# A change to a kernel

A Trainium2 kernel in raw Bass. Each change is traced through the code before it is run; then its result is given, and at the end why.

## The inputs

From the reference program:

~~~python
D_MODEL = 1024
BATCH = 1
SEQ = 1024
DEPTH = 2
DEC_BATCH = 8
DEC_SEQ = 1
PAST_LEN = 1024
PAGE_SIZE = 128
N_A = DEPTH // 2
N_B = DEPTH - N_A
M_HEADS = 4
M_DK = 128
M_DV = 256
M_CHUNK = 64
M_IN = 2 * M_HEADS * M_DK + 2 * M_HEADS * M_DV + 2 * M_HEADS
D_FF = 2816
CONV_W = 3
MLA_HEADS = 16
Q_LORA = 384
KV_LORA = 256
QK_NOPE = 64
QK_ROPE = 32
V_HEAD = 64
ROPE_THETA = 10000.0
Q_BLOCK = 128
ATT_SCALE = (QK_NOPE + QK_ROPE) ** -0.5
EPS = 1e-6
kernel_name = 'yoco_mlstm_mla_convffn_adaln_step'
~~~

The reference program's inputs, by name, type and shape:

~~~text
x_prompt: float32 [1, 1024, 1024]
x_sample: float32 [8, 1, 1024]
state_mlstm_C: float32 [1, 8, 4, 128, 256]
state_mlstm_n: float32 [1, 8, 4, 128]
state_mlstm_m: float32 [1, 8, 4]
state_conv: float32 [2, 8, 2, 2816]
cache_ckv: float32 [80, 128, 256]
cache_kpe: float32 [80, 128, 32]
page_table: int32 [8, 8]
c_prompt: float32 [1, 1024]
c_sample: float32 [8, 1024]
g_norm1: float32 [2, 1024]
g_norm2: float32 [2, 1024]
w_ada: float32 [2, 1024, 6144]
b_ada: float32 [2, 6144]
w_up: float32 [2, 1024, 5632]
w_conv: float32 [2, 3, 2816]
b_conv: float32 [2, 2816]
w_down: float32 [2, 2816, 1024]
w_m_in: float32 [1, 1024, 3080]
b_m_gates: float32 [1, 8]
g_m_head: float32 [1, 4, 256]
w_m_out: float32 [1, 1024, 1024]
g_kv_in: float32 [1024]
w_ada_kv: float32 [1024, 2048]
b_ada_kv: float32 [2048]
w_dkv: float32 [1024, 288]
g_kv: float32 [256]
w_uk: float32 [256, 16, 64]
w_uv: float32 [256, 16, 64]
w_dq: float32 [1, 1024, 384]
g_q: float32 [1, 384]
w_uq: float32 [1, 384, 1536]
w_o: float32 [1, 1024, 1024]
g_final: float32 [1024]
~~~

## The kernel

This version passes the check below. Parts that the changes do not touch are left out, as marked.

~~~python
from contextlib import ExitStack, contextmanager
import concourse.bass as bass
from concourse import mybir
F32 = mybir.dt.float32
F32R = mybir.dt.float32r
I32 = mybir.dt.int32
ALU = mybir.AluOpType
ACT = mybir.ActivationFunctionType
AX = mybir.AxisListType
P = 128
D = 1024
KT = D // P
SEQ = 1024
NS = 8
NT = SEQ + NS
# ... lines 16 to 18 left out
DV = 256
NCK = SEQ // P
NF = 2816 // P
EPS = 1e-6
MH = 16
KVL = 256
ATT_SCALE = float(64 + 32) ** -0.5
SH1, SC1, GT1, SH2, SC2, GT2 = 0, 8, 16, 24, 32, 40
MODL = 48
SHKV, SCKV = 96, 104
NMOD = 112
# ... lines 30 to 36 left out
U_DQ = U_DKV + 3
U_PAIR = U_DQ + 3
UPP = 6
U_FF1 = U_PAIR + 4 * UPP
# ... lines 41 to 43 left out
T_HEAD, TPH = 3, 22
T_N1 = T_HEAD + HEADS * TPH
T_FF0 = T_N1 + 1
TPF = 12
FF_FILLS = 4 + 10 * TPF + 8
T_N2 = T_FF0 + FF_FILLS
T_DKV = T_N2 + 1
# ... lines 51 to 64 stand in the diff
    def done(self, ins):
        ins.then_inc(self.sem, 1)
        self.k += 1
    def sync(self):
        at = self.base + self.k
        self.eng.wait_ge(self.sem, at if self.i is None else self.i * self.per + at)
    def link(self, ins):
        self.done(ins)
        self.sync()
    @contextmanager
    def loop(self, start, end, per):
        self.base += self.k - start * per
        self.k, self.per = 0, per
        with self.eng.Fori(start, end) as i:
            self.i = i
            yield i
            assert self.k == per, (self.k, per)
        self.base += end * per
        self.k, self.i = 0, None
# ... lines 84 to 86 left out
def program(nc, t, ctx):
    def sem(name):
        return ctx.enter_context(nc.semaphore(name))
    ps = ctx.enter_context(nc.psum_tensor("ps", [P, 8, 512], F32))
# ... lines 91 to 94 left out
    def flat(T, n, off=0):
        o = 1536 * (T % 2) + off
        return psf[:, o:o + n]
    START, LIMIT = 16512, 229344
    class Region:
        def __init__(self, at):
            self.at = at
        def __call__(self, name, shape, dt=F32):
            n = 4
            for d in shape[1:]:
                n *= d
            n = (n + 31) // 32 * 32
            out = nc.alloc_sbuf_tensor_at(name, shape, dt, offset=self.at)
            self.at += n
            assert self.at <= LIMIT, (name, self.at, LIMIT)
            return out
    R = Region(START)
    x = R("x", [P, KT, NT])
    raw = [R(f"w_raw{j}", [P, KT, P]) for j in range(2)]
    hi = [R(f"w_hi{j}", [P, KT, P], F32R) for j in range(2)]
    lo = [R(f"w_lo{j}", [P, KT, P], F32R) for j in range(2)]
    araw = [R(f"ada_raw{j}", [P, KT, P]) for j in range(2)]
    mod = R("mod", [P, NMOD, NC9])
# ... lines 118 to 122 left out
    ident = R("ident", [P, P])
# ... lines 124 to 128 left out
    R = Region(BASE)
# ... lines 130 to 133 left out
    dm, p_ = R("decay", [P, NCK, P]), R("p_m", [P, SEQ])
    wk, qw = R("wk", [P, NCK, P]), R("qw", [P, SEQ])
    R.at = o_pair
# ... lines 137 to 159 left out
    Q = Region(o_pair)
    g_, li, lf, m_ = (Q(n, [HEADS, NT]) for n in ("gate_g", "gate_li", "gate_lf", "gate_m"))
    Q = Region(o_hs)
    t3 = Q("gate_cols", [96, SEQ])
    rows = Q("gate_rows", [HEADS, 3, NT])
    Q = Region(o_bc + 4128)
    b_ = Q("gate_b", [HEADS, NT])
    Q = Region(o_bc + 8256)
    reset = Q("gate_reset", [HEADS, SEQ])
    nb = lambda t_, k, n=SEQ: t_[:, k * n:(k + 1) * n]
    M = dict(hnh=hnh_m, hnl=hnl_m, qT=nbuf_m[:, 0:NT], kT=nbuf_m[:, NT:2 * NT],
# ... lines 171 to 177 left out
             act_per=22, dve_per=PER["dve_m"])
# ... lines 179 to 182 left out
    R = Region(LIMIT - 2 * 4 * KT * P)
    hi.append(R("w_hi2", [P, KT, P], F32R))
    lo.append(R("w_lo2", [P, KT, P], F32R))
    R = Region(o_va)
# ... lines 187 to 189 left out
    TOP = LIMIT - 2 * 4 * KT * P
    ada_rows.append(Region(TOP - 4096)("ada_rows_f", [NC9, 2, 512]))
    def ffn_buffers(n):
        R = Region(BASE)
# ... lines 194 to 211 left out
    R = Region(BASE)
    B1 = dict(F0, sq=R("norm_squares_f0", [P, 2, SEQ]), acc=R("norm_sum_f0", [P, NT]))
    R = Region(BASE)
    L = {}
    L["ckh"], L["ckl"] = R("ck_head", [P, 2, NT], F32R), R("ck_rest", [P, 2, NT], F32R)
    L["cos"], L["sin"] = R("cos", [P, NT]), R("sin", [P, NT])
    o_kpr = R.at
    L["kpr"] = R("k_rot", [P, NT])
    L["cks"], L["kps"] = R("ck_samples", [P, 2, NS]), R("k_rot_samples", [32, NS])
    qsn, qsp = R("q_samples", [64, MH, NS]), R("q_rot_samples", [32, MH, NS])
# ... lines 222 to 229 left out
    assert R.at <= TOP, (R.at, TOP)
# ... lines 231 to 233 left out
    BL = dict(hnh=hn_L[0], hnl=hn_L[1], acc=acc_l, rstd=rstd_l,
              sq=nbuf_l[:, 0:2048].rearrange("p (j n) -> p j n", j=2),
              xr=nbuf_l[:, 0:2048].rearrange("p (j n) -> p j n", j=2),
              hf=nbuf_l[:, 2048:4096].rearrange("p (j n) -> p j n", j=2))
    R = Region(o_L)
    sq_l = R("norm_squares_l", [P, 2, SEQ])
# ... lines 240 to 257 stand in the diff
    E = Region(BASE)
    sum_f1 = E("norm_sum_f1", [P, NT])
    early = [(E(f"pages_ckv{j}", [P, NCK, KVL]), E(f"pages_kpe{j}", [P, NCK, 32])) for j in range(2)]
    Z["pt"] = E("pages", [1, NS * NCK], I32)
    assert E.at <= o_kpr
# ... lines 263 to 265 left out
    Q = Region(o_L)
    Z["cT"] = [R("keys_c0", [P, 2, SEQ + 1]), Q("keys_c1", [P, 2, SEQ + 1])]
    Z["kT"] = [R("keys_rot0", [32, SEQ + 1]), Q("keys_rot1", [32, SEQ + 1])]
# ... lines 269 to 276 left out
    B3 = dict(F1, sq=Q("norm_squares_f1", [P, 2, SEQ]), acc=sum_f1)
# ... lines 278 to 291 left out
    w_split = sem("w_split")
# ... lines 293 to 299 left out
    full = sem("full")
# ... lines 301 to 307 left out
    x_done = sem("x_done")
# ... lines 309 to 339 left out
    latent_out = sem("latent_out")
    q_ready = sem("q_ready")
    nm_ready = sem("nm_ready")
# ... lines 343 to 348 stand in the diff
    z_pe = sem("z_pe")
    z_dve = sem("z_dve")
    z_qb = sem("z_qb")
# ... lines 352 to 360 left out
    free = [sem("free0"), sem("free1")]
    pt_full = [sem("pt_full0"), sem("pt_full1")]
    pt_copied = [sem("pt_copied0"), sem("pt_copied1")]
    kv_loaded = [sem(f"kv_loaded{j}") for j in range(4)]
    A = Steps(nc.scalar, act_step)
    def fl(eng, T, i=0, tper=0):
        eng.wait_ge(full, T + 1 + i * tper)
    def ev(eng, T, i=0, tper=0):
        eng.wait_ge(free[T % 2], T // 2 + 1 + i * (tper // 2))
# ... lines 370 to 379 stand in the diff
        pool, s = nc.gpsimd, ring(u + per)
        pool.wait_ge(w_loaded[u % 2], (u // 2 + 1) * 16 + i * (per // 2 * 16))
        if free_fill is not None:
            fl(pool, free_fill, i, tper)
        pool.tensor_tensor(hi[s][:, 0:n, :], raw[u % 2][:, 0:n, :],
                           ones[:, :].unsqueeze(1).to_broadcast([P, n, P]), ALU.mult).then_inc(w_head, 1)
        pool.wait_ge(w_head, u + 1 + i * per)
        pool.tensor_tensor(lo[s][:, 0:n, :], raw[u % 2][:, 0:n, :], hi[s][:, 0:n, :].bitcast(F32),
                           ALU.subtract).then_inc(w_split, 1)
    def ring(u):
        if u < U_FF0:
            return [0, 1, 0, 1, 0, 0, 1, 0, 3][0 if u == U_GATES else 1 + (u - U_HEAD) % UPH]
        return (u - U_FF0) % 3
    def load_ada(u, i=0, per=0):
        if not (isinstance(i, int) and u + i * per < 2):
            nc.sync.wait_ge(a_used, u - 1 + i * per)
        at = u + i * per
        nc.sync.dma_start(araw[u % 2][:, :, :], t["ada_units"][bass.ds(at, 1)]
                          .rearrange("a p k c -> p (a k) c")).then_inc(a_loaded[u % 2], 16)
    def pe_ada_units(g, parts, bank, i=0, per=0, before=None):
        pe = nc.tensor
        if 0 in parts and before is not None:
            pe.wait_ge(a_free, before + i * per)
        for a in parts:
            pe.wait_ge(a_loaded[a % 2], (2 * g + a // 2 + 1) * 16 + i * (per * 32))
# ... lines 405 to 419 left out
    def dve_ada(g, bank, i=0, per=0):
        dve = nc.vector
        dve.wait_ge(a_turned, g + 1 + i * per)
        at = 4 * g + i * (4 * per)
# ... lines 424 to 427 left out
    def products(out, wh, wl, xh, xl, cols, first, last):
        for p_, (w, v) in enumerate(((wh, xh), (wh, xl), (wl, xh))):
            for c, (a, b) in enumerate(cols):
                mm = nc.tensor.matmul(out(c), w, v[:, a:b], start=(first and p_ == 0),
                                      stop=(last and p_ == 2))
        return mm
    THIRDS = [(c * CH, (c + 1) * CH) for c in range(3)]
    def pe_up(u, i, per, T, tper, xh, xl, wait_k=None):
# ... lines 436 to 438 left out
        for kt in range(KT):
# ... lines 440 to 444 left out
    def pe_down(us, i, per, T, tper, tiles, tile_ready=None):
# ... lines 446 to 471 left out
    def act_squares(n, x_final, B):
        act = nc.scalar
        for k in range(KT):
            x_final(k)
            used = 6 * n + (0 if k < 2 else max(1, k - 2))
            if used:
                act.wait_ge(sq_used, used)
            act.activation(B["sq"][:, k % 2, :], x[:, k, 0:SEQ], ACT.Square).then_inc(sq_ready, 1)
        x_final(KT)
        act.activation(nsm[:, :, :], x[:, :, SEQ:NT], ACT.Square).then_inc(sq_ready, 1)
# ... lines 482 to 513 left out
        A.link(act.activation(dst, flat(T, NT), ACT.Ln, scale=1.0 / width, bias=eps[:, 0:1]))
        act.activation(dst, dst, ACT.Exp, scale=-0.5).then_inc(free[T % 2], 1)
    def dve_norm_out(n, T, gain, scale_tile, shift_tile, B, S, used=None, keep=False):
# ... lines 517 to 545 left out
    def act_norm_out(n, shift_tile, B, used=None):
# ... lines 547 to 582 left out
    def pool_ffn(U, T, last):
        fills = ff_units()
        for k in range(4):
            split_unit(U + k, 0, 0, last if k < 3 else T, 0)
        with nc.gpsimd.Fori(1, 11) as i:
            for k in range(6):
                split_unit(U + 4 + k - 6, i, 6, T + fills[4 + k - 3] - 12, 12)
        for k in range(2):
            split_unit(U + 64 + k, 0, 0, T + 9 * 12 + fills[4 + k + 3], 0)
# ... lines 592 to 673 left out
        per = 2 + 14 + 1
# ... lines 675 to 704 left out
        sp = nc.sync
# ... lines 706 to 757 left out
        used = [T_HEAD + f for f in (12 - TPH, -1, 0, 1, 3, 2, 10, 9)]
# ... lines 759 to 830 left out
        qT, kT, vT, va, p_, wk, qw, ca, hs = (M[n] for n in ("qT", "kT", "vT", "va", "p", "wk", "qw", "caug", "hs"))
# ... lines 832 to 905 left out
    def act_mlstm(M):
        act = nc.scalar
        act_rows(M)
        with A.loop(0, HEADS, M["act_per"]) as h:
# ... lines 910 to 921 left out
            for c in range(NCK):
                ins = act.activation(M["wk"][:, c, :], flat(T(4), P, c * P), ACT.Copy,
                                     scale=M["colh"][:, 1, c:c + 1])
# ... lines 925 to 929 left out
            for b in range(NS):
                ins = act.activation(M["cs"][:, b, :], M["cs"][:, b, :], ACT.Copy,
                                     scale=M["bc"][:, 1, SEQ + b:SEQ + b + 1])
# ... lines 933 to 938 left out
            for c in range(NCK):
# ... lines 940 to 943 left out
                A.link(act.activation(M["hs"][:, c, 0:DV], flat(T(9), DV, 512 * (c % 2)), ACT.Square,
                                      accum_out=M["hv"][:, 0, c:c + 1]))
# ... lines 946 to 956 left out
    def dve_mlstm(S, M):
# ... lines 958 to 960 left out
        with S.loop(0, HEADS, M["dve_per"]) as h:
# ... lines 962 to 967 left out
            for c in range(NCK):
                ins = dve.scalar_tensor_tensor(M["dm"][:, c, :], bc[:, 0, c * P:(c + 1) * P],
# ... lines 970 to 996 left out
            for g in range(2):
                dve.wait_ge(samp_pe, 2 + g + 4 * h)
                for b in range(4):
                    bb = 4 * g + b
                    ins = dve.scalar_tensor_tensor(cs[:, bb, :], flat(T(8), DV, b * DV),
# ... lines 1002 to 1056 left out
            for j in range(2):
# ... lines 1058 to 1062 left out
                dve.scalar_tensor_tensor(of[:, j, 0:SEQ], flat(T2, SEQ), M["ghl"][:, j:j + 1],
                                         M["so"][:, j, 0:SEQ], ALU.mult, ALU.mult)\
                   .then_inc(free[T2 % 2], 1)
                ev(dve, T2, h, TPH)
                S.sync()
                dve.sem_inc(of_ready, 1)
                dve.wait_ge(oh_ready, j + 1 + 2 * h)
                dve.tensor_tensor(M["ol"][:, j, :], M["of"][:, j, :], M["oh"][:, j, :].bitcast(F32),
                                  ALU.subtract).then_inc(hho_ready, 1)
                if j == 0:
                    dve_ada(G_HEAD + 2, 6, h, GPH)
            dve.sem_inc(head_free, 1)
# ... lines 1075 to 1101 stand in the diff
                pe_up(u + k, 0, 0, T + k, 0, B["hnh"], B["hnl"], 9 * n + 2 if k == 0 else None)
        pe = nc.tensor
        for r, T, sums in ((3, T_CKN, L["ck_sum"]), (4, T_QN, L["cq_sum"])):
            pe.wait_ge(ss_ready, r + 1)
            take(T)
            for a, b in SUMS:
                mm = pe.matmul(flat(T, b - a, a), ones[:, :], sums[:, a:b], start=True, stop=True)
            mm.then_inc(full, 1)
    def latent_squares(S, T, raw_, tiles, sums, two):
# ... lines 1111 to 1119 left out
        dve.sem_inc(ss_ready, 1)
    def latent_split(S, T, raw_, tiles, gcol, rstd, xh, xl, first):
# ... lines 1122 to 1130 left out
        dve.sem_inc(lat_split, 1)
    def act_latent_raw(T, raw_, tiles):
        act = nc.scalar
        for k in range(tiles):
            fl(act, T + k)
            act.activation(raw_[:, k, :].rearrange("p (c n) -> p c n", n=CH), slot(T + k), ACT.Copy)\
               .then_inc(free[(T + k) % 2], 1)
    def act_latent_head(T, raw_, tiles, rstd, xh, first):
        act = nc.scalar
        act_rstd(T, tiles * P, rstd)
        for k in range(tiles):
            act.wait_ge(lat_ready, first + k + 1)
            act.activation(xh[:, k, :], raw_[:, k, :], ACT.Copy).then_inc(lat_head, 1)
    def dve_latent(S, B, L):
        dve = nc.vector
        T = T_DKV + 2
        cos, sin, ta, tb = L["cos"], L["sin"], L["ta0"], L["tb0"]
# ... lines 1148 to 1150 left out
        dve.tensor_tensor(c3(tb[64:96, :]), slot(T)[96:128], c3(sin[96:128, :]), ALU.mult)\
           .then_inc(free[T % 2], 1)
# ... lines 1153 to 1156 left out
        dve_norm_out(3, T_N2, 2, MODL + SC1, MODL + SH1, B, S, T_DKV + 2, keep=True)
        dve.wait_ge(hn_ready, 9 * 4)
        latent_squares(S, T_DKV, L["ckr"], 2, L["ck_sum"], L["sqt"])
        latent_squares(S, T_DQ, L["cqr"], 3, L["cq_sum"], L["sqt"])
        latent_split(S, T_CKN, L["ckr"], 2, lambda k: gn[:, 5, k:k + 1], L["ck_sum"],
                     L["ckh"], L["ckl"], 0)
        S.link(dve.tensor_copy(L["cks"][:, :, :], L["ckr"][:, :, SEQ:NT]))
        dve.sem_inc(latent_out, 1)
        latent_split(S, T_QN, L["cqr"], 3, lambda k: gn[:, 5, 2 + k:3 + k], L["cq_sum"],
                     L["cqh"], L["cql"], 2)
    def pe_attention(L, N):
# ... lines 1168 to 1369 stand in the diff
            for g in range(NCK):
                page = sp.value_load(Z["pt"][0:1, bass.ds(b * NCK + g, 1)], min_val=0, max_val=t["n_phys"] - 1)
                sp.dma_start(Z["kc"][j][:, g, :], t["cache_ckv"][bass.ds(page, 1)]
# ... lines 1373 to 1386 stand in the diff
            load(j, j)
        with sp.Fori(1, NS // 4) as i:
            for j in range(4):
# ... lines 1390 to 1395 left out
    def pe_two_sequences(hp, i, Z):
        pe = nc.tensor
        for j in range(2):
# ... lines 1399 to 1401 left out
            for a in range(2):
# ... lines 1403 to 1407 left out
                mm.then_inc(full, 1)
            for g in range(NCK):
                mm = pe.transpose(flat(T(2), P, g * P)[0:32], kp[:, g, :], ident[:, :])
            mm.then_inc(full, 1)
# ... lines 1412 to 1464 left out
        for p_ in range(8):
# ... lines 1466 to 1478 left out
    def act_samples(Z):
# ... lines 1480 to 1482 left out
        with act.Fori(0, NS // 4) as i:
            for hp in range(2):
# ... lines 1485 to 1489 left out
                for j in range(2):
                    T = T_SAMP + 8 * hp + 6 + j
                    act.wait_ge(z_nm, 1 + j + 2 * hp + 4 * i)
                    act.activation(Z["pr"][j][:, :], flat(T, SEQ + 1)[0:MH], ACT.Exp, bias=Z["nm"][:, j:j + 1],
                                   accum_out=Z["rs"][:, j:j + 1]).then_inc(free[T % 2], 1)
# ... lines 1495 to 1514 left out
                    dve.tensor_reduce(Z["nm"][:, j:j + 1], flat(T, SEQ + 1)[0:MH], AX.X, ALU.max, negate=True)\
# ... lines 1516 to 1538 left out
            S.done(dve.tensor_copy(Z["at"][r, :, :], v[r, :, e, :]))
# ... lines 1540 to 1547 left out
    def _(sp):
        for dst, name in ((sc, "c"), (b_ada, "b_ada"), (gn, "gains"), (ident, "ident"), (cmask, "cmask"),
                          (reset, "reset"), (gf, "g_final"), (gh, "g_head"), (bg, "b_gates"), (m0, "state_m")):
# ... lines 1551 to 1557 left out
        for l, (n, F, U) in enumerate(((1, F0, U_FF0), (4, F1, U_FF1))):
# ... lines 1559 to 1567 left out
            if l == 0:
                sp.wait_ge(out_done, 64)
                sp.dma_start(L["cos"][:, :], t["cos"]).then_inc(tables_in, 16)
                sp.dma_start(L["sin"][:, :], t["sin"]).then_inc(tables_in, 16)
# ... lines 1572 to 1578 left out
    def _(pool):
        pool.wait_ge(ones_ready, 2)
        pool_sum_squares(0, B0)
        pool_mlstm()
        pool_sum_squares(1, B1)
        pool_ffn(U_FF0, T_FF0, T_N1 - 1)
# ... lines 1585 to 1591 stand in the diff
        act.wait_ge(s_const, 10 * 16)
        act.wait_ge(ones_ready, 2)
        act.activation(sc[:, :, :], sc[:, :, :], ACT.Silu).then_inc(silu_ready, 1)
        act_squares(0, x_in, B0)
# ... lines 1596 to 1598 left out
        act_squares(1, x_added(27), B1)
# ... lines 1600 to 1607 left out
        act_norm_out(3, MODL + SH1, BL, T_DKV + 2)
        act_latent_raw(T_DQ, L["cqr"], 3)
        act_latent_head(T_CKN, L["ckr"], 2, L["ck_sum"], L["ckh"], 0)
        act_latent_head(T_QN, L["cqr"], 3, L["cq_sum"], L["cqh"], 2)
        act.wait_ge(latent_out, 1)
        act.dma_start(t["ckv_out"], L["ckr"][:, :, :]).then_inc(out_done, 16)
        act.dma_start(t["kpe_out"], L["kpr"][64:96, :]).then_inc(out_done, 16)
        act.dma_start(N["amask"][:, :], t["amask"]).then_inc(tables_in, 16)
# ... lines 1616 to 1622 stand in the diff
        act_squares(4, x_added(226), F1)
        act_rstd(T_N4, D, F1["rstd"][:, :])
    @block.tensor
    def _(pe):
# ... lines 1627 to 1629 left out
        for g in range(G_HEAD):
            pe_ada_units(g, range(4), 6 + g % 2, before=g - 1 if g > 1 else None)
# ... lines 1632 to 1646 left out
    def _(dve):
        S = Steps(dve, dve_step)
# ... lines 1649 to 1683 left out
def kernel(**a):
# ... lines 1685 to 1723 left out
        for pp in range(2):
# ... lines 1725 to 1780 left out
    t["row_scratch"] = nc.dram_tensor("row_scratch", (4, 3, 1032), _mybir.dt.float32, kind="Internal").ap()
# ... lines 1782 to 1795 left out
~~~

## The check

Each version is built for the chip and then run in the instruction-level simulator with its race detector on. The run must end, and the outputs must be finite and agree with the reference within bounds. A version can fail by a data race, a semaphore race, a deadlock, NaN or inf, wrong values, a read of memory that it has not written, or a refusal by the build. The simulator fills memory that was never written with NaN and refuses most reads of bytes that still belong to an earlier tile.

## Change 1, to the kernel above

~~~diff
--- before.py
+++ after.py
@@ -51,14 +51,31 @@
 T_DQ = T_DKV + 3
 T_CKN = T_DQ + 3
 T_QN = T_CKN + 1
-T_PAIR, TPP, TP1 = T_QN + 1, 50, 21
-TQ, TR, TK, TV = range(4)
-T_SAMP = T_PAIR + 4 * TPP
+T_PAIR, PAIRS = T_QN + 1, 2 * 4
+TQ, TR, TK = range(3)
+T_SAMP = T_PAIR + PAIRS * 20 + 4 * KT
+def pair_fill(p, k):
+    return T_PAIR + 20 * p + KT * max(0, (p - 1) // 2) + k
+def wo_fill(i, m):
+    return T_PAIR + 20 * (2 * i + 2) + KT * i + (3 if i < 3 else 0) + m
+def v_fill(p):
+    return pair_fill(p, 3) + (KT if p % 2 == 0 and p else 0)
+def score_fill(p, n):
+    return v_fill(p) + 1 + n
+PAIR_UNITS = []
+for _p in range(PAIRS):
+    PAIR_UNITS.append((_p, "main"))
+    if _p % 2 == 0 and _p:
+        PAIR_UNITS += [(_p // 2 - 1, "out0"), (_p // 2 - 1, "out1")]
+    PAIR_UNITS.append((_p, "values"))
+PAIR_UNITS += [(3, "out0"), (3, "out1")]
+def pair_unit(p, kind):
+    return U_PAIR + PAIR_UNITS.index((p, kind))
 TPS = 4
 T_N3 = T_SAMP + NS * TPS
 T_FF1 = T_N3 + 1
 T_N4 = T_FF1 + FF_FILLS
-PER = {"dve_m": 34, "act_n": 8, "dve_n": 74, "dve_z": 28}
+PER = {"dve_m": 34, "dve_z": 28}
 class Steps:
     def __init__(self, eng, sem):
         self.eng, self.sem, self.base, self.k, self.i, self.per = eng, sem, 0, 0, None, 0
@@ -240,18 +257,23 @@
     B2 = dict(BL, sq=sq_l, acc=R("norm_sum_l", [P, NT]))
     R = Region(o_L)
     L["cqh"], L["cql"] = R("cq_head", [P, 3, NT], F32R), R("cq_rest", [P, 3, NT], F32R)
-    N = dict(qsn=qsn, qsp=qsp, act_per=PER["act_n"], dve_per=PER["dve_n"])
+    N = dict(qsn=qsn, qsp=qsp)
     o_mask = R.at
     N["amask"] = R("causal_mask", [P, P])
-    N["nm"], N["rs"], N["ri"] = R("neg_max", [P, 2]), R("row_sum", [P, 4]), R("row_inv", [P, 2])
+    N["nm"], N["rs"] = R("neg_max", [P, 4]), R("row_sum", [P, 8])
+    Q = Region(o_kpr)
+    N["ri"], N["att"] = Q("row_inv", [P, 2, 2, P]), Q("att_turned", [P, 2, 256])
+    assert Q.at <= o_kpr + 4 * NT
     o_att = R.at
     N["q"], N["k"] = R("q_heads", [P, 2, SEQ]), R("k_heads", [P, 2, SEQ])
     N["v"] = R("v_tokens", [P, NCK, P])
-    N["pex"] = R("p_exp", [P, 2, SEQ])
-    N["pt"] = R("p_turned", [P, 4, 512])
-    N["att"] = R("att_tokens", [P, NCK, P])
+    N["pex"] = R("p_exp", [P, 4, SEQ])
+    pt_ = R("p_turned", [P, 6, 512])
+    N["pt"] = [pt_[:, j, :] for j in range(6)] + [araw[j // 2][:, 4 * (j % 2):4 * (j % 2) + 4, :]
+                                                  .rearrange("p k c -> p (k c)") for j in range(4)]
     N["ath"], N["atl"] = R("att_head", [P, 2, SEQ], F32R), R("att_rest", [P, 2, SEQ], F32R)
     N["ta"], N["tb"] = R("rot_a", [64, NT]), R("rot_b", [64, NT])
+    assert R.at <= TOP, (R.at, TOP)
     R = Region(o_att)
     Z = {}
     Z["wuk"], Z["wuv"] = R("w_uk_turned", [64, MH, KVL]), R("w_uv_plain", [P, 2, SEQ])
@@ -343,6 +365,9 @@
     o_full = sem("o_full")
     o_free = sem("o_free")
     at_head = sem("at_head")
+    at_ready = sem("at_ready")
+    ri_ready = sem("ri_ready")
+    inv_copied = sem("inv_copied")
     samp_w = sem("samp_w")
     pages_in = sem("pages_in")
     kv_used = sem("kv_used")
@@ -370,10 +395,10 @@
     def take(T, i=0, tper=0):
         if not (isinstance(i, int) and T // 2 + i * (tper // 2) == 0):
             nc.tensor.wait_ge(free[T % 2], T // 2 + i * (tper // 2))
-    def load_unit(u, i=0, per=0, n=KT):
+    def load_unit(u, i=0, per=0, n=KT, place=None):
         if not (isinstance(i, int) and u + i * per < 2):
             nc.sync.wait_ge(w_split, u - 1 + i * per)
-        at = u + i * per
+        at = u + i * per if place is None else place
         nc.sync.dma_start(raw[u % 2][:, 0:n, :], t["w_units"][bass.ds(at, 1), :, 0:n, :]
                           .rearrange("a p k c -> p (a k) c")).then_inc(w_loaded[u % 2], 16)
     def split_unit(u, i, per, free_fill, tper, n=KT):
@@ -1075,27 +1100,61 @@
             dve.wait_ge(a_free, G_HEAD + GPH + h * GPH)
             dve_add_down(T(14), h, TPH, GT1, M["tmp"])
     HALVES = [(0, 512), (512, 1024)]
-    GROUPS = [(n, k0, min(4, n % 8 + 1 - k0)) for n in range(16) for k0 in range(0, n % 8 + 1, 4)]
-    NG = len(GROUPS)
+    def key_blocks(m):
+        return 2 * m + 2
+    CHUNKS = []
+    for u_ in range(9):
+        if u_ >= 3 and u_ % 2 == 0:
+            CHUNKS.append(("inv", u_ // 2 - 2, 0))
+        if u_ < 8:
+            CHUNKS += [("p", u_, j) for j in range(u_ // 2 + 1)]
+    CHUNKS.append(("inv", 3, 0))
+    NCH = len(CHUNKS)
+    P_CHUNKS = [c for c in CHUNKS if c[0] == "p"]
+    def chunk(c):
+        at = CHUNKS.index(c)
+        return at % 2, at // 2
+    def chunk_full(eng, p, c):
+        side, at = chunk(c)
+        eng.wait_ge(pt_full[side], at + 1 + p * (NCH // 2))
+    def copies_before(p, c):
+        at = CHUNKS.index(c)
+        return p * COPIES[at % 2] + sum(1 for k in range(at % 2, at, 2) if CHUNKS[k][0] == "p")
+    COPIES = [sum(1 for k in range(s, NCH, 2) if CHUNKS[k][0] == "p") for s in range(2)]
+    def chunk_take(pe, p, c):
+        at = CHUNKS.index(c)
+        if at >= 2:
+            q, before = p, CHUNKS[at - 2]
+        elif p:
+            q, before = p - 1, CHUNKS[at - 2 + NCH]
+        else:
+            return
+        if before[0] == "p":
+            pe.wait_ge(pt_copied[at % 2], copies_before(q, before) + 1)
+        else:
+            pe.wait_ge(inv_copied, 4 * q + before[1] + 1)
+    def ring_at(c):
+        return P_CHUNKS.index(c) % 10
     def pool_mla():
         for k in range(3):
             split_unit(U_DKV + k, 0, 0, T_FF0 + FF_FILLS - 1 if k < 2 else T_FF0 + FF_FILLS - 1, 0)
         for k in range(3):
             split_unit(U_DQ + k, 0, 0, T_DKV + k, 0)
-        fl(nc.gpsimd, T_DQ + 2)
-        used = [TK, TV, TP1 + TK, TP1 + TV, 49, 49]
-        with nc.gpsimd.Fori(0, 4) as i:
-            for k in range(UPP):
-                f = used[k - 3] if k >= 3 else used[k + 3] - TPP
-                split_unit(U_PAIR + k, i, UPP, T_PAIR + f, TPP, 2 if k in (1, 3) else KT)
+        used = [T_DQ, T_DQ + 1, T_DQ + 2]
+        for p, kind in PAIR_UNITS:
+            u = pair_unit(p, kind)
+            split_unit(u, 0, 0, used[u - U_PAIR], 0, 2 if kind == "values" else KT)
+            used.append(pair_fill(p, TK) if kind == "main" else v_fill(p) if kind == "values"
+                        else wo_fill(p, KT - 1))
     def sp_mla():
         for k in range(3):
             load_unit(U_DKV + k)
         for k in range(3):
             load_unit(U_DQ + k)
-        with nc.sync.Fori(0, 4) as i:
-            for k in range(UPP):
-                load_unit(U_PAIR + k, i, UPP, 2 if k in (1, 3) else KT)
+        for p, kind in PAIR_UNITS:
+            at = U_PAIR + (6 * (p // 2) + 2 * (p % 2) + (kind == "values") if kind in ("main", "values")
+                           else 6 * p + 4 + (kind == "out1"))
+            load_unit(pair_unit(p, kind), 0, 0, 2 if kind == "values" else KT, at)
     def pe_latent(B, L):
         for n, u, T in ((2, U_DKV, T_DKV), (3, U_DQ, T_DQ)):
             for k in range(3):
@@ -1168,202 +1227,276 @@
         pe = nc.tensor
         ckh, ckl, cqh, cql = L["ckh"], L["ckl"], L["cqh"], L["cql"]
         pe.wait_ge(lat_split, 2)
-        with pe.Fori(0, 4) as i:
-            for pp in range(2):
-                T = lambda k: T_PAIR + 21 * pp + k
-                u = U_PAIR + 2 * pp
-                pe.wait_ge(w_split, u + 1 + i * UPP)
-                s = ring(u)
-                for part in range(2):
-                    take(T(TQ + part), i, TPP)
-                    for kt in range(3):
-                        mm = products(lambda c: flat(T(TQ + part), 512 if c < 2 else NS, 512 * c),
-                                      hi[s][:, 3 * part + kt, :], lo[s][:, 3 * part + kt, :],
-                                      cqh[:, kt, :], cql[:, kt, :], HALVES + [(SEQ, NT)],
-                                      kt == 0, kt == 2)
-                    mm.then_inc(full, 1)
-                take(T(TK), i, TPP)
+        def queries_keys(p):
+            u = pair_unit(p, "main")
+            s = ring(u)
+            pe.wait_ge(w_split, u + 1)
+            if p:
+                pe.wait_ge(o_free, 4 * p - 1)
+            for part, T in ((0, pair_fill(p, TQ)), (1, pair_fill(p, TR))):
+                take(T)
+                for kt in range(3):
+                    mm = products(lambda c: flat(T, 512 if c < 2 else NS, 512 * c),
+                                  hi[s][:, 3 * part + kt, :], lo[s][:, 3 * part + kt, :],
+                                  cqh[:, kt, :], cql[:, kt, :], HALVES + [(SEQ, NT)],
+                                  kt == 0, kt == 2)
+                mm.then_inc(full, 1)
+            T = pair_fill(p, TK)
+            take(T)
+            for kt in range(2):
+                mm = products(lambda c: flat(T, 512, 512 * c), hi[s][:, 6 + kt, :],
+                              lo[s][:, 6 + kt, :], ckh[:, kt, :], ckl[:, kt, :], HALVES,
+                              kt == 0, kt == 1)
+            mm.then_inc(full, 1)
+        def values_of_tokens(p):
+            u, T = pair_unit(p, "values"), v_fill(p)
+            s = ring(u)
+            pe.wait_ge(w_split, u + 1)
+            take(T)
+            for j in range(NCK):
+                tk = slice(j * P, (j + 1) * P)
                 for kt in range(2):
-                    mm = products(lambda c: flat(T(TK), 512, 512 * c), hi[s][:, 6 + kt, :],
-                                  lo[s][:, 6 + kt, :], ckh[:, kt, :], ckl[:, kt, :], HALVES,
-                                  kt == 0, kt == 1)
-                mm.then_inc(full, 1)
-                s = ring(u + 1)
-                pe.wait_ge(w_split, u + 2 + i * UPP)
-                take(T(TV), i, TPP)
-                for j in range(NCK):
-                    tk = slice(j * P, (j + 1) * P)
-                    for kt in range(2):
-                        for p_, (a, b) in enumerate(((ckh, hi), (ckh, lo), (ckl, hi))):
-                            mm = pe.matmul(flat(T(TV), P, j * P), a[:, kt, tk], b[s][:, kt, :],
-                                           start=(kt + p_ == 0), stop=(kt == 1 and p_ == 2))
-                mm.then_inc(full, 1)
-                ev(pe, T(TK), i, TPP)
-                pe.wait_ge(q_ready, 1 + pp + 2 * i)
-                pair = lambda n: n + pp * 16
-                def scores(n):
-                    e, qt = n // 8, n % 8
-                    take(T(4 + n), i, TPP)
-                    w = (qt + 1) * P
-                    for c in range(0, w, 512):
-                        mm = pe.matmul(flat(T(4 + n), min(512, w - c), c),
-                                       N["q"][0:96, e, qt * P:(qt + 1) * P],
-                                       N["k"][0:96, e, c:min(w, c + 512)], start=True, stop=True)
-                    mm.then_inc(full, 1)
-                def turn(n):
-                    ev(pe, T(4 + n), i, TPP)
-                    for g, (gn_, k0, m) in enumerate(GROUPS):
-                        if gn_ == n:
-                            if g >= 2:
-                                pe.wait_ge(pt_copied[g % 2], g // 2 + pp * NG // 2 + i * NG)
-                            for k in range(m):
-                                mm = pe.transpose(ps[:, 6 + g % 2, k * P:(k + 1) * P],
-                                                  N["pex"][:, n % 2, (k0 + k) * P:(k0 + k + 1) * P],
-                                                  ident[:, :])
-                            mm.then_inc(pt_full[g % 2], 1)
-                def values(n):
-                    e, qt = n // 8, n % 8
-                    if n >= 2:
-                        pe.wait_ge(o_free, pair(n - 1) + 32 * i)
-                    if n == 0:
-                        ev(pe, T(TV), i, TPP)
-                    o = ps[:, 2 + 3 * (n % 2), 0:64]
-                    for g, (gn_, k0, m) in enumerate(GROUPS):
-                        if gn_ == n:
-                            pe.wait_ge(pt_copied[g % 2], g // 2 + 1 + pp * NG // 2 + i * NG)
-                            for k in range(m):
-                                mm = pe.matmul(o, N["pt"][:, g % 4, k * P:(k + 1) * P],
-                                               N["v"][:, k0 + k, e * 64:(e + 1) * 64],
-                                               start=(k0 + k == 0), stop=(k0 + k == qt))
-                    mm.then_inc(o_full, 1)
-                scores(0)
-                for n in range(17):
-                    if n < 15:
-                        scores(n + 1)
-                    if n < 16:
-                        turn(n)
-                    if n:
-                        values(n - 1)
-                pe.wait_ge(o_free, pair(16) + 32 * i)
-                take(T(20), i, TPP)
-                for qt in range(NCK):
-                    mm = pe.transpose(flat(T(20), P, qt * P), N["att"][:, qt, :], ident[:, :])
-                mm.then_inc(full, 1)
-            T = lambda k: T_PAIR + k
-            pe.wait_ge(w_split, U_PAIR + 6 + i * UPP)
-            ev(pe, T(41), i, TPP)
+                    for p_, (a, b) in enumerate(((ckh, hi), (ckh, lo), (ckl, hi))):
+                        mm = pe.matmul(flat(T, P, j * P), a[:, kt, tk], b[s][:, kt, :],
+                                       start=(kt + p_ == 0), stop=(kt == 1 and p_ == 2))
+            mm.then_inc(full, 1)
+        def scores(p, n):
+            e, qt, T = n % 4 // 2, n // 4 * 2 + n % 2, score_fill(p, n)
+            take(T)
+            w = (qt + 1) * P
+            for c in range(0, w, 512):
+                mm = pe.matmul(flat(T, min(512, w - c), c),
+                               N["q"][0:96, e, qt * P:(qt + 1) * P],
+                               N["k"][0:96, e, c:min(w, c + 512)], start=True, stop=True)
+            mm.then_inc(full, 1)
+        def turn(p, u):
+            m = u // 2
+            ev(pe, score_fill(p, 2 * u + 1))
+            for j in range(m + 1):
+                chunk_take(pe, p, ("p", u, j))
+                side, _ = chunk(("p", u, j))
+                at = 0
+                for kb in (2 * j, 2 * j + 1):
+                    for t_ in range(2):
+                        if kb <= 2 * m + t_:
+                            mm = pe.transpose(ps[:, 6 + side, at:at + P],
+                                              N["pex"][:, (2 * u + t_) % 4, kb * P:(kb + 1) * P],
+                                              ident[:, :])
+                            at += P
+                mm.then_inc(pt_full[side], 1)
+        def values(p, m, kbs):
+            o = ps[:, 2 + 3 * (m % 2), 16:16 + 256]
+            if kbs[0] == 0:
+                if 4 * p + m >= 2:
+                    pe.wait_ge(o_free, 4 * p + m - 1)
+                if m == 0:
+                    ev(pe, v_fill(p))
+            for kb in kbs:
+                for e in range(2):
+                    c = ("p", 2 * m + e, kb // 2)
+                    if kb % 2 == 0 or kb == kbs[0]:
+                        pe.wait_ge(pt_copied[chunk(c)[0]], copies_before(p, c) + 1)
+                    a = P if kb == 2 * m + 1 else 0
+                    mm = pe.matmul(o[64 * e:64 * e + 64, a:256],
+                                   N["v"][:, kb, e * 64:(e + 1) * 64],
+                                   N["pt"][ring_at(c)][:, 256 * (kb % 2):256 * (kb % 2) + 256 - a],
+                                   start=(kb == 0), stop=(kb == 2 * m + 1))
+            if kbs[-1] == 2 * m + 1:
+                mm.then_inc(o_full, 1)
+                c = ("inv", m, 0)
+                chunk_take(pe, p, c)
+                side, _ = chunk(c)
+                pe.wait_ge(ri_ready, 4 * p + m + 1)
+                for t_ in range(2):
+                    mm = pe.transpose(ps[:, 6 + side, t_ * P:(t_ + 1) * P], N["ri"][:, m % 2, t_, :], ident[:, :])
+                mm.then_inc(pt_full[side], 1)
+        def out(i):
+            us = [pair_unit(i, "out0"), pair_unit(i, "out1")]
+            pe.wait_ge(w_split, us[1] + 1)
+            pe.wait_ge(at_ready, 8 * (i + 1))
             for m in range(KT):
-                take(T(42 + m), i, TPP)
+                T = wo_fill(i, m)
+                take(T)
                 for pp in range(2):
-                    s = ring(U_PAIR + 4 + pp)
-                    mm = products(lambda c: flat(T(42 + m), 512, 512 * c), hi[s][:, m, :], lo[s][:, m, :],
+                    s = ring(us[pp])
+                    mm = products(lambda c: flat(T, 512, 512 * c), hi[s][:, m, :], lo[s][:, m, :],
                                   N["ath"][:, pp, :], N["atl"][:, pp, :], HALVES, pp == 0, pp == 1)
                 mm.then_inc(full, 1)
+        for p in range(PAIRS):
+            queries_keys(p)
+            if p:
+                values(p - 1, 3, range(8))
+            if p and p % 2 == 0:
+                out(p // 2 - 1)
+            values_of_tokens(p)
+            ev(pe, pair_fill(p, TK))
+            pe.wait_ge(q_ready, 1 + p)
+            for n in range(2):
+                scores(p, n)
+            for u in range(1, 9):
+                if u < 8:
+                    scores(p, 2 * u)
+                if u >= 3:
+                    m = (u - 3) // 2
+                    values(p, m, range(m + 1) if u % 2 else range(m + 1, 2 * m + 2))
+                if u < 8:
+                    scores(p, 2 * u + 1)
+                turn(p, u - 1)
+        values(PAIRS - 1, 3, range(8))
+        out(3)
+    def copy_chunks(eng, p, u, side, N):
+        for j in range(u // 2 + 1):
+            c = ("p", u, j)
+            if chunk(c)[0] == side:
+                chunk_full(eng, p, c)
+                k = 20 * p + P_CHUNKS.index(c) - 10
+                if k >= 0:
+                    eng.wait_ge(o_full, 4 * (k // 20) + P_CHUNKS[k % 20][1] // 2 + 1)
+                w = 384 if j == u // 2 else 512
+                dst, src = N["pt"][ring_at(c)][:, 0:w], ps[:, 6 + side, 0:w]
+                ins = eng.tensor_copy(dst, src) if side else eng.activation(dst, src, ACT.Copy)
+                ins.then_inc(pt_copied[side], 1)
     def act_attention(N):
         act = nc.scalar
         q, k_ = N["q"], N["k"]
-        with A.loop(0, 4, N["act_per"]) as i:
-            for pp in range(2):
-                T = lambda k: T_PAIR + 21 * pp + k
-                fl(act, T(TQ), i, TPP)
-                for e in range(2):
-                    A.done(act.activation(q[0:64, e, :], flat(T(TQ), SEQ)[64 * e:64 * e + 64], ACT.Copy,
-                                          scale=ATT_SCALE))
-                    ins = act.activation(N["qsn"][:, bass.ds(4 * i + 2 * pp + e, 1), :],
-                                         flat(T(TQ), NS, SEQ)[64 * e:64 * e + 64].unsqueeze(1),
-                                         ACT.Copy, scale=ATT_SCALE)
-                    if e:
-                        ins.then_inc(free[T(TQ) % 2], 1)
-                    else:
-                        A.done(ins)
-                fl(act, T(TK), i, TPP)
-                A.done(act.activation(k_[0:64, 0, :], flat(T(TK), SEQ)[0:64], ACT.Copy))
-                act.activation(k_[0:64, 1, :], flat(T(TK), SEQ)[64:128], ACT.Copy)\
-                   .then_inc(free[T(TK) % 2], 1)
-                pair = lambda n: n + pp * 16
-                def exps(n):
-                    w = (n % 8 + 1) * P
-                    act.wait_ge(nm_ready, pair(n + 1) + 32 * i)
-                    if n >= 2:
-                        g = [j for j, gr in enumerate(GROUPS) if gr[0] == n - 2][-1]
-                        act.wait_ge(pt_full[g % 2], g // 2 + 1 + pp * NG // 2 + i * NG)
-                    act.activation(N["pex"][:, n % 2, 0:w], flat(T(4 + n), w), ACT.Exp,
-                                   bias=N["nm"][:, n % 2:n % 2 + 1], accum_out=N["rs"][:, n % 4:n % 4 + 1])\
-                       .then_inc(free[T(4 + n) % 2], 1)
-                exps(0)
-                for n in range(16):
-                    if n < 15:
-                        exps(n + 1)
-                    copy_group(act, n, 0, i, pp, N)
-                fl(act, T(20), i, TPP)
-                act.activation(N["ath"][:, pp, :], flat(T(20), SEQ), ACT.Copy).then_inc(at_head, 1)
-    def copy_group(eng, n, side, i, pp, N):
-        for g, (gn_, k0, m) in enumerate(GROUPS):
-            if gn_ == n and g % 2 == side:
-                eng.wait_ge(pt_full[side], g // 2 + 1 + pp * NG // 2 + i * NG)
-                if g >= 4:
-                    eng.wait_ge(o_full, GROUPS[g - 4][0] + 1 + pp * 16 + 32 * i)
-                dst, src = N["pt"][:, g % 4, 0:m * P], ps[:, 6 + side, 0:m * P]
-                ins = eng.tensor_copy(dst, src) if side else eng.activation(dst, src, ACT.Copy)
-                ins.then_inc(pt_copied[side], 1)
+        def inverse_rows(p, m):
+            c = ("inv", m, 0)
+            side, _ = chunk(c)
+            chunk_full(act, p, c)
+            if 4 * p + m >= 2:
+                act.wait_ge(at_ready, 4 * p + m - 1)
+            act.activation(N["att"][:, m % 2, :], ps[:, 6 + side, 0:256], ACT.Copy).then_inc(inv_copied, 1)
+        def head_of_out(p, m):
+            act.wait_ge(o_free, 4 * p + m + 1)
+            act.activation(N["ath"][:, p % 2, 256 * m:256 * m + 256], N["att"][:, m % 2, :], ACT.Copy)\
+               .then_inc(at_head, 1)
+        def exps(p, n):
+            qt, T = n // 4 * 2 + n % 2, score_fill(p, n)
+            w = (qt + 1) * P
+            act.wait_ge(nm_ready, 16 * p + n + 1)
+            if 16 * p + n >= 4:
+                pq, u = divmod((16 * p + n - 4) // 2, 8)
+                chunk_full(act, pq, ("p", u, u // 2))
+            act.activation(N["pex"][:, n % 4, 0:w], flat(T, w), ACT.Exp,
+                           bias=N["nm"][:, n % 4:n % 4 + 1], accum_out=N["rs"][:, n % 8:n % 8 + 1])\
+               .then_inc(free[T % 2], 1)
+        for p in range(PAIRS):
+            T = pair_fill(p, TQ)
+            fl(act, T)
+            for e in range(2):
+                A.done(act.activation(q[0:64, e, :], flat(T, SEQ)[64 * e:64 * e + 64], ACT.Copy,
+                                      scale=ATT_SCALE))
+                ins = act.activation(N["qsn"][:, 2 * p + e:2 * p + e + 1, :],
+                                     flat(T, NS, SEQ)[64 * e:64 * e + 64].unsqueeze(1),
+                                     ACT.Copy, scale=ATT_SCALE)
+                if e:
+                    ins.then_inc(free[T % 2], 1)
+                else:
+                    A.done(ins)
+            T = pair_fill(p, TK)
+            fl(act, T)
+            A.done(act.activation(k_[0:64, 0, :], flat(T, SEQ)[0:64], ACT.Copy))
+            act.activation(k_[0:64, 1, :], flat(T, SEQ)[64:128], ACT.Copy).then_inc(free[T % 2], 1)
+            if p:
+                inverse_rows(p - 1, 3)
+                head_of_out(p - 1, 3)
+            exps(p, 0)
+            exps(p, 1)
+            for u in range(1, 9):
+                for n in (2 * u, 2 * u + 1):
+                    if n < 16:
+                        exps(p, n)
+                if u >= 3 and u % 2 == 0:
+                    inverse_rows(p, u // 2 - 2)
+                copy_chunks(act, p, u - 1, 0, N)
+                if u >= 3 and u % 2 == 0:
+                    head_of_out(p, u // 2 - 2)
+        inverse_rows(PAIRS - 1, 3)
+        head_of_out(PAIRS - 1, 3)
     def dve_attention(S, L, N):
         dve = nc.vector
         q, k_, ta, tb = N["q"], N["k"], N["ta"], N["tb"]
         for e in range(2):
             S.done(dve.tensor_copy(k_[64:96, e, :], L["kpr"][64:96, 0:SEQ]))
-        with S.loop(0, 4, N["dve_per"]) as i:
-            for pp in range(2):
-                T = lambda k: T_PAIR + 21 * pp + k
-                fl(dve, T(TR), i, TPP)
-                S.done(dve.scalar_tensor_tensor(ta[:, :], flat(T(TR), NT)[0:64], ATT_SCALE,
-                                                L["cos"][0:64, :], ALU.mult, ALU.mult))
-                dve.scalar_tensor_tensor(tb[:, :], flat(T(TR), NT)[64:128], ATT_SCALE,
-                                         L["sin"][64:128, :], ALU.mult, ALU.mult)\
-                   .then_inc(free[T(TR) % 2], 1)
-                ev(dve, T(TR), i, TPP)
-                S.sync()
-                for e in range(2):
-                    r = slice(32 * e, 32 * e + 32)
-                    S.done(dve.tensor_tensor(q[64:96, e, :], ta[r, 0:SEQ], tb[r, 0:SEQ], ALU.add))
-                    S.done(dve.tensor_tensor(N["qsp"][:, bass.ds(4 * i + 2 * pp + e, 1), :],
-                                             ta[r, SEQ:NT].unsqueeze(1), tb[r, SEQ:NT].unsqueeze(1),
-                                             ALU.add))
-                S.sync()
-                dve.sem_inc(q_ready, 1)
-                fl(dve, T(TV), i, TPP)
-                dve.tensor_copy(N["v"][:, :, :].rearrange("p j c -> p (j c)"), flat(T(TV), SEQ))\
-                   .then_inc(free[T(TV) % 2], 1)
-                pair = lambda n: n + pp * 16
-                def row_max(n):
-                    qt = n % 8
-                    fl(dve, T(4 + n), i, TPP)
-                    d = flat(T(4 + n), P, qt * P)
-                    S.link(dve.tensor_tensor(d, d, N["amask"][:, :], ALU.add))
-                    dve.tensor_reduce(N["nm"][:, n % 2:n % 2 + 1], flat(T(4 + n), (qt + 1) * P), AX.X,
-                                      ALU.max, negate=True).then_inc(nm_ready, 1)
-                def out(n):
-                    e, qt = n // 8, n % 8
-                    ev(dve, T(4 + n), i, TPP)
-                    S.link(dve.reciprocal(N["ri"][:, n % 2:n % 2 + 1], N["rs"][:, n % 4:n % 4 + 1]))
-                    dve.wait_ge(o_full, pair(n + 1) + 32 * i)
-                    dve.tensor_scalar(N["att"][:, qt, e * 64:(e + 1) * 64], ps[:, 2 + 3 * (n % 2), 0:64],
-                                      N["ri"][:, n % 2:n % 2 + 1], None, ALU.mult).then_inc(o_free, 1)
-                row_max(0)
-                for n in range(17):
-                    if n < 15:
-                        row_max(n + 1)
+        S.sync()
+        def rotate(p):
+            T = pair_fill(p, TR)
+            fl(dve, T)
+            S.done(dve.scalar_tensor_tensor(ta[:, :], flat(T, NT)[0:64], ATT_SCALE,
+                                            L["cos"][0:64, :], ALU.mult, ALU.mult))
+            dve.scalar_tensor_tensor(tb[:, :], flat(T, NT)[64:128], ATT_SCALE,
+                                     L["sin"][64:128, :], ALU.mult, ALU.mult)\
+               .then_inc(free[T % 2], 1)
+            ev(dve, T)
+            S.sync()
+            for e in range(2):
+                r = slice(32 * e, 32 * e + 32)
+                S.done(dve.tensor_tensor(q[64:96, e, :], ta[r, 0:SEQ], tb[r, 0:SEQ], ALU.add))
+                S.done(dve.tensor_tensor(N["qsp"][:, 2 * p + e:2 * p + e + 1, :],
+                                         ta[r, SEQ:NT].unsqueeze(1), tb[r, SEQ:NT].unsqueeze(1),
+                                         ALU.add))
+            S.sync()
+            dve.sem_inc(q_ready, 1)
+        def row_max(p, n):
+            qt, T = n // 4 * 2 + n % 2, score_fill(p, n)
+            fl(dve, T)
+            d = flat(T, P, qt * P)
+            S.link(dve.tensor_tensor(d, d, N["amask"][:, :], ALU.add))
+            dve.tensor_reduce(N["nm"][:, n % 4:n % 4 + 1], flat(T, (qt + 1) * P), AX.X,
+                              ALU.max, negate=True).then_inc(nm_ready, 1)
+        def inverses(p, m):
+            for n in range(4 * m, 4 * m + 4):
+                e = n % 4 // 2
+                ev(dve, score_fill(p, n))
+                ins = dve.reciprocal(N["ri"][:, m % 2, n % 2, 64 * e:64 * e + 64],
+                                     N["rs"][:, n % 8:n % 8 + 1].to_broadcast([P, 64]))
+                if n % 4 == 3:
+                    ins.then_inc(ri_ready, 1)
+                else:
+                    S.done(ins)
+        def out_scaled(p, m):
+            dve.wait_ge(inv_copied, 4 * p + m + 1)
+            dve.wait_ge(o_full, 4 * p + m + 1)
+            dve.tensor_tensor(N["att"][:, m % 2, :], ps[:, 2 + 3 * (m % 2), 16:16 + 256],
+                              N["att"][:, m % 2, :], ALU.mult).then_inc(o_free, 1)
+        def out_rest(p, m):
+            dve.wait_ge(at_head, 4 * p + m + 1)
+            dve.tensor_tensor(N["atl"][:, p % 2, 256 * m:256 * m + 256], N["att"][:, m % 2, :],
+                              N["ath"][:, p % 2, 256 * m:256 * m + 256].bitcast(F32),
+                              ALU.subtract).then_inc(at_ready, 1)
+        def add_out(i):
+            for m in range(KT):
+                T = wo_fill(i, m)
+                fl(dve, T)
+                dve.scalar_tensor_tensor(x[:, m, 0:SEQ], flat(T, SEQ), mod[:, MODL + GT1 + m, 0:1],
+                                         x[:, m, 0:SEQ], ALU.mult, ALU.add).then_inc(free[T % 2], 1)
+        for p in range(PAIRS):
+            rotate(p)
+            if p:
+                out_scaled(p - 1, 3)
+                out_rest(p - 1, 3)
+            if p and p % 2 == 0:
+                add_out(p // 2 - 1)
+            T = v_fill(p)
+            fl(dve, T)
+            dve.tensor_copy(N["v"][:, :, :].rearrange("p j c -> p (j c)"), flat(T, SEQ))\
+               .then_inc(free[T % 2], 1)
+            row_max(p, 0)
+            row_max(p, 1)
+            for u in range(1, 9):
+                for n in (2 * u, 2 * u + 1):
                     if n < 16:
-                        copy_group(dve, n, 1, i, pp, N)
-                    if n:
-                        out(n - 1)
-                dve.wait_ge(at_head, 1 + pp + 2 * i)
-                dve.tensor_tensor(N["atl"][:, pp, :], flat(T(20), SEQ), N["ath"][:, pp, :].bitcast(F32),
-                                  ALU.subtract).then_inc(free[T(20) % 2], 1)
-            for m in range(KT):
-                T42 = T_PAIR + 42 + m
-                fl(dve, T42, i, TPP)
-                dve.scalar_tensor_tensor(x[:, m, 0:SEQ], flat(T42, SEQ), mod[:, MODL + GT1 + m, 0:1],
-                                         x[:, m, 0:SEQ], ALU.mult, ALU.add).then_inc(free[T42 % 2], 1)
+                        row_max(p, n)
+                if u % 2 == 0:
+                    inverses(p, u // 2 - 1)
+                    if u >= 3:
+                        out_scaled(p, u // 2 - 2)
+                copy_chunks(dve, p, u - 1, 1, N)
+                if u >= 3 and u % 2 == 0:
+                    out_rest(p, u // 2 - 2)
+        out_scaled(PAIRS - 1, 3)
+        out_rest(PAIRS - 1, 3)
+        add_out(3)
     def sp_samples(Z):
         sp = nc.sync
         def load(b, j):
@@ -1373,14 +1506,13 @@
                              .rearrange("a p c -> p (a c)")).then_inc(kv_loaded[j], 16)
                 sp.dma_start(Z["kp"][j][:, g, :], t["cache_kpe"][bass.ds(page, 1)]
                              .rearrange("a p c -> p (a c)")).then_inc(kv_loaded[j], 16)
-        last = T_PAIR + 3 * TPP + TP1
-        ev(sp, last + TR)
-        fl(sp, last + TV)
+        ev(sp, pair_fill(PAIRS - 1, TR))
+        fl(sp, v_fill(PAIRS - 1))
         sp.dma_start(Z["pt"][:, :], t["page_table"]).then_inc(pages_in, 16)
         sp.wait_ge(pages_in, 16)
         for j in range(2):
             load(j, j)
-        fl(sp, T_PAIR + 4 * TPP - 1)
+        fl(sp, wo_fill(3, KT - 1))
         sp.dma_start(Z["wuk"][:, :, :], t["w_ukT"]).then_inc(samp_w, 16)
         sp.dma_start(Z["wuv"][:, :, :], t["w_uv"]).then_inc(samp_w, 16)
         for j in range(2, 4):
@@ -1585,7 +1717,7 @@
         pool_sum_squares(2, B2)
         pool_mla()
         pool_sum_squares(3, B3)
-        pool_ffn(U_FF1, T_FF1, T_PAIR + 4 * TPP - 1)
+        pool_ffn(U_FF1, T_FF1, wo_fill(3, KT - 1))
         pool_sum_squares(4, F1)
     @block.scalar
     def _(act):
@@ -1616,7 +1748,7 @@
         act.wait_ge(out_done, 16 * 6)
         act_attention(N)
         act_samples(Z)
-        act_squares(3, lambda k: ev(act, T_PAIR + 42 + k + 3 * TPP) if k < KT else act.wait_ge(x_done, 136), B3)
+        act_squares(3, lambda k: ev(act, wo_fill(3, k)) if k < KT else act.wait_ge(x_done, 136), B3)
         act_rstd(T_N3, D, F1["rstd"][:, :])
         act_norm_out(4, MODL + SH2, F1)
         act_ffn(4, 1, T_FF1, F1)
~~~

### Trace

1. Hunks in the diff's order.
 - Constants: new fill numbers (`pair_fill`, `wo_fill`, `v_fill`, `score_fill`) and a unit order `PAIR_UNITS`; `act_n` and `dve_n` go.
 - Buffers: `pex` has 4 rows, `pt` has 6 tiles plus four views of `araw`, `ri` and `att` sit on `k_rot`, `nm` has 4 columns and `rs` 8.
 - Semaphores: `at_ready`, `ri_ready`, `inv_copied` are added.
 - `load_unit` takes `place`.
 - `CHUNKS` numbers the uses of PSUM banks 6 and 7 (side = index % 2); `chunk_take` and `chunk_full` turn a number into a wait.
 - `pool_mla` and `sp_mla` are unrolled over 24 units.
 - `pe_attention`, `act_attention` and `dve_attention` are rewritten: scores per pair and value products into bank 2 or 5, columns 16 to 271.
 - The sample loads, `pool_ffn` and `act_squares` get new fill names.

2. Fill numbers. The pairs start at offsets 0, 20, 40, 68, 88, 116, 136, 164 from `T_PAIR`. For p=2, `wo_fill(0, m)` is 40+3+m = 43..50, `v_fill(2)` is 51 and the scores are 52..67, so pair 3 starts at 68. For p=7 the scores end at 183, `wo_fill(3, m)` is 184..191, and `T_SAMP` is 160+32 = 192. The order on PE (three fills, out, values, scores) matches. The numbers are dense.

3. Units. `PAIR_UNITS` runs m0 v0 m1 v1 m2 out0 out1 v2 m3 ..., 24 entries, as 4*UPP was. `used[u - U_PAIR]` names the consumer of u-3, which fits a ring of three. For unit 7 (v2) that is unit 4, whose last reader is TK of pair 2, issued before it. The `place` formula gives 6*(p//2)+2*(p%2)+kind, the old order in DRAM. Nothing breaks here.

4. Does reusing `k_rot` for `ri` and `att` race with the `kpe_out` DMA? The sizes are 2048+2048 = 4096 bytes against 4128. ScalarE waits `out_done` for 16*6 before `act_attention`, and the first `inverses` waits `ev(dve, score_fill(p, n))`, which only later exps release. The VectorE reads of `kpr` into `k_` end at the new `S.sync()`. Ordered.

5. Bank 5 or 2: can `values(p - 1, 3)` meet a reader of TQ or TR? With four heads `T_PAIR` is 233, so TQ is odd (banks 3-5) and TR even (banks 0-2). `values(p-1, 3)` writes bank 5. `take` of TK, also odd, has already waited for TQ to be released. TR's tail lies in bank 2, and the take for `v_fill` waits for it before `values(p, 0)`. The skill's bank-by-quadrant rule is kept. The two heads' groups use partitions 0-63 and 64-127, which are different quadrants, so their `start` clears do not meet.

6. `nm`, `rs`, `pex`. `exps(n)` rewrites `pex[n % 4]` after the last chunk of unit (n-4)//2. `rs[n % 8]` is rewritten by n+8, whose `nm_ready` comes from VectorE after the inverses; for the fourth column `inverse_rows` comes before that exps on ScalarE. These hold, provided the chunk numbering is right.

7. Chunk numbers, by hand. The loop `for u_ in range(9)` adds the inverse first when `u_` is 4, 6 or 8, and then unit `u_`. Unit `u_` has u_//2+1 chunks.
 - Unit 0: index 0. Unit 1: index 1. Unit 2: indices 2, 3. Unit 3: indices 4, 5.
 - `("inv", 0, 0)`: index 6. Unit 4: 7, 8, 9. Unit 5: 10, 11, 12.
 - `("inv", 1, 0)`: 13. Unit 6: 14-17. Unit 7: 18-21. Inverse 2: 22. Inverse 3: 23.
 NCH is 24, and there are 20 "p" chunks. The question is whether PE issues them in this order.

8. PE, p=0. In trip u the body is `scores(p, 2 * u)`, the values, `scores(p, 2 * u + 1)`, `turn(p, u - 1)`.
 - u=1: turn(0), index 0. u=2: turn(1), index 1. Neither has an earlier user.
 - u=3: `values(0, 0, range(1))` needs the copies of indices 0 and 1, which ScalarE and VectorE make in their trips 1 and 2. Then turn(2): index 2 waits `pt_copied[0]` >= 1 and index 3 waits `pt_copied[1]` >= 1. Both are reached.
 - u=4: m = (4-3)//2 = 0 and the blocks are `range(1, 2)`. `kbs[-1] == 2 * m + 1` holds (1 == 1), so the inverse chunk is issued in this call, ahead of `turn(p, 3)`.
 So PE's order is inverse 0, then unit 3, while `CHUNKS` has unit 3 (4, 5) before inverse 0 (6).

9. What that inverse waits for. `chunk_take(pe, 0, ("inv", 0, 0))`: at = 6, so `q, before = p, CHUNKS[at - 2]` gives `("p", 3, 0)` at index 4. The branch `pe.wait_ge(pt_copied[at % 2], copies_before(q, before) + 1)` counts the "p" entries at 0 and 2, giving 2, so PE waits for `pt_copied[0]` >= 3.
 The third increment of `pt_copied[0]` is the copy of index 4, unit 3's first chunk. It must first be transposed by `turn(0, 3)`, which PE issues later in the same trip.

10. Can ScalarE supply the third increment another way? In trip u=4 it runs exps(8), exps(9), `inverse_rows(0, 0)`, then `copy_chunks(act, 0, 3, 0, N)`. exps(9) needs the nm of scores(9), issued on PE only after the blocked values call, so ScalarE already stops there. Even beyond that, `inverse_rows` waits `pt_full[0]` >= 6//2+1 = 4, while PE has made 2. Only side-0 copies increment `pt_copied[0]`, and ScalarE has made just those of indices 0 and 2. VectorE stops in `row_max(0, 9)` at `fl` of the same missing score. There is no way out.

11. Other places, briefly. `at_ready` 8*(i+1) matches four per pair over two pairs. `att` is guarded by `at_ready`, `inv_copied`, `o_free` and `at_head`. The PE reads of `ri` finish before its rewrite through the earlier `out_scaled`. `out_scaled` has one PSUM input, which is allowed. Whether the extra roughly 8 KiB in the attention region stays under `TOP` depends on lines left out, so the total cannot be formed.

12. Weighing. The finding in steps 8 to 10 is certain on every schedule: in the first pair PE waits for a copy of a chunk that it has itself yet to produce. The unseen space total and the new 64-partition outputs at partition 64 are only possible faults. The forecast is that the run stops with PE, ScalarE and VectorE all waiting in trip u=4 of pair 0.

Verdict before the run: it deadlocks (chance of passing: 4 in 100).

### Result

The version deadlocked.

~~~text
DeadlockException: Deadlock detected!
simulate(): machine quiescent with 13 timeline(s) still parked — deadlock:
  Core 0: DVE waits for PE, PE waits for ACT, ACT waits for DVE.
  The program has branches, so an instruction said to be still to come may never run.
  Core 0: DVE is stuck at I-12357 (TensorTensor, kernel.py:1444): full (Sem120) is 246 and must be >= 247. PE I-6955 (Matmult, kernel.py:1268) would add 1, but comes 4 instructions after I-6950, where PE is stuck; 220 more instructions would add to it.
  Core 0: PE is stuck at I-6950 (EventSemaphore, just before kernel.py:1311): pt_copied0 (Sem190) is 2 and must be >= 3. ACT I-3198 (Activation, kernel.py:1357) would add 1, but comes 3 instructions after I-3193, wher
~~~

## Trying a fix

Steps 8 to 10 found it: PE's `pt_copied0` is 2 and must be >= 3, and DVE's `full` 246, needing 247, is `score_fill(0, 9)`. `CHUNKS` must put each inverse before unit `u_ - 1`, where PE and ScalarE already put it; only the list is wrong.

~~~diff
--- before.py
+++ after.py
@@ -1104,9 +1104,8 @@
         return 2 * m + 2
     CHUNKS = []
-    for u_ in range(9):
+    for u_ in range(1, 9):
         if u_ >= 3 and u_ % 2 == 0:
             CHUNKS.append(("inv", u_ // 2 - 2, 0))
-        if u_ < 8:
-            CHUNKS += [("p", u_, j) for j in range(u_ // 2 + 1)]
+        CHUNKS += [("p", u_ - 1, j) for j in range((u_ - 1) // 2 + 1)]
     CHUNKS.append(("inv", 3, 0))
     NCH = len(CHUNKS)
~~~

The inverses become indices 4, 10, 18 and 23, still of 24, and inverse 0 waits for two side-0 copies, both already made. Index 6 then waits for `inv_copied` >= 1, which ScalarE supplies before its copy of unit 3. The sides now hold 9 and 11 copies, and `COPIES` recounts them; `P_CHUNKS` keeps its order. A second fault, in left-out sample code or in the 64-partition outputs, may have been hidden; a pass is likelier. Chance of passing: 77 in 100.

The patched version passed the check.

The run confirms that the deadlock is gone and that the build and the compared outputs hold; the patched version was not run on a chip. The patch cures the fault and gives up nothing of the change. The two edited places belong to one reordering and were run together. The other place to mend is the issue order: the inverse would follow the turn on PE, and `inverse_rows` on ScalarE and `out_scaled` on VectorE would have to move behind their copies.

## Why change 1 failed

The deciding rule comes from the code: on each side, chunk numbers must follow PE's issue order, because `chunk_take` and `chunk_full` turn list positions into waits on that side's counts. Before the change `GROUPS` numbered only the turned groups, in the order in which `turn` issued them, and no inverse used these banks.

A chip would hang too (not run), since these waits are in the program; the Trainium skill's page "Debugging Trainium Hangs" names unsatisfiable semaphore waits as a cause.

The trace in hindsight. The forecast before the run was right. Steps 7 to 10 decided it: list order against PE order, then the wait that no engine could satisfy.

Step 6 made its result depend on the chunk numbering, which step 7 wrote out and step 8 compared with PE's order.

Step 11 left the space total open because lines are omitted. The simulator's start settles that the version built, and with it the build's acceptance of the outputs at partition 64. The patched version keeps both and passed. Step 4 took the `out_done` count of 16*6 from a wait whose other increments are partly left out.

To carry over. When a list numbers the uses of a shared ring and waits are computed from list positions, write out the producer's issue order for the first trips and compare it with the list for each slot of the ring, especially where one kind of entry is issued inside another routine.
